# A change to a kernel

A Trainium2 kernel in Tile. Each change is traced through the code before it is run; then its result is given, and at the end why.

## The inputs

From the reference program:

~~~python
D_MODEL = 1024
BATCH = 1
SEQ = 2048
DEPTH = 1
N_MIXERS = 2
EPS = 1e-6
GLA_HEADS = 4
GLA_DK = D_MODEL // 2 // GLA_HEADS
GLA_DV = D_MODEL // GLA_HEADS
GLA_GATE_RANK = 16
GLA_GATE_TAU = 16.0
GLA_CHUNK = 64
GLA_IN = 2 * GLA_HEADS * GLA_DK + GLA_HEADS * GLA_DV + GLA_GATE_RANK + GLA_HEADS * GLA_DV
MLA_HEADS = 8
MLA_NOPE = 128
MLA_ROPE = 64
MLA_V = D_MODEL // MLA_HEADS
MLA_Q_LORA = D_MODEL // 4
MLA_KV_LORA = D_MODEL // 8
MLA_IN = MLA_Q_LORA + MLA_KV_LORA + MLA_ROPE
MLA_SCALE = (MLA_NOPE + MLA_ROPE) ** -0.5
ROPE_THETA = 10000.0
Q_BLOCK = 128
MOE_GROUPS = 8
MOE_PER_GROUP = 8
MOE_EXPERTS = MOE_GROUPS * MOE_PER_GROUP
MOE_TOPK = 2
MOE_FF = D_MODEL // 4
MOE_BLOCK = 128
kernel_name = 'hybrid_gla_mla_hier_moe'
_drawn_inputs = setup_inputs
def setup_inputs(seed: int = 0) -> dict:
    key = jax.random.key(seed)
    ks = jax.random.split(key, 24)
    f32 = jnp.float32
    n_gla = (DEPTH + N_MIXERS - 1) // N_MIXERS
    n_mla = DEPTH // N_MIXERS
    def nrm(k, shape, fan_in):
        return jax.random.normal(k, shape, f32) * (fan_in ** -0.5)
    def gain(k, shape):
        return 1.0 + 0.1 * jax.random.normal(k, shape, f32)
    x = jax.random.normal(ks[0], (BATCH, SEQ, D_MODEL), f32)
    offsets = jax.random.randint(ks[1], (BATCH, 1), 0, 4096, dtype=jnp.int32)
    positions = offsets + jnp.arange(SEQ, dtype=jnp.int32)[None, :]
    return {
        'x': x,
        'positions': positions,
        'attn_norm': gain(ks[2], (DEPTH, D_MODEL)),
        'ffn_norm': gain(ks[3], (DEPTH, D_MODEL)),
        'final_norm': gain(ks[4], (D_MODEL,)),
        'gla_w_in': nrm(ks[5], (n_gla, D_MODEL, GLA_IN), D_MODEL),
        'gla_w_gate': nrm(ks[6], (n_gla, GLA_GATE_RANK, GLA_HEADS * GLA_DK), GLA_GATE_RANK),
        'gla_b_gate': 0.1 * jax.random.normal(ks[7], (n_gla, GLA_HEADS * GLA_DK), f32),
        'gla_out_norm': gain(ks[8], (n_gla, GLA_DV)),
        'gla_w_o': nrm(ks[9], (n_gla, GLA_HEADS * GLA_DV, D_MODEL), GLA_HEADS * GLA_DV),
        'mla_w_in': nrm(ks[10], (n_mla, D_MODEL, MLA_IN), D_MODEL),
        'mla_q_norm': gain(ks[11], (n_mla, MLA_Q_LORA)),
        'mla_w_uq': nrm(ks[12], (n_mla, MLA_Q_LORA, MLA_HEADS, MLA_NOPE + MLA_ROPE), MLA_Q_LORA),
        'mla_kv_norm': gain(ks[13], (n_mla, MLA_KV_LORA)),
        'mla_w_uk': nrm(ks[14], (n_mla, MLA_KV_LORA, MLA_HEADS, MLA_NOPE), MLA_KV_LORA),
        'mla_w_uv': nrm(ks[15], (n_mla, MLA_KV_LORA, MLA_HEADS, MLA_V), MLA_KV_LORA),
        'mla_w_o': nrm(ks[16], (n_mla, MLA_HEADS * MLA_V, D_MODEL), MLA_HEADS * MLA_V),
        'moe_w_group': nrm(ks[17], (DEPTH, D_MODEL, MOE_GROUPS), D_MODEL),
        'moe_w_expert': nrm(ks[18], (DEPTH, D_MODEL, MOE_EXPERTS), D_MODEL),
        'moe_w1': nrm(ks[19], (DEPTH, MOE_EXPERTS, D_MODEL, MOE_FF), D_MODEL),
        'moe_w3': nrm(ks[20], (DEPTH, MOE_EXPERTS, D_MODEL, MOE_FF), D_MODEL),
        'moe_w2': nrm(ks[21], (DEPTH, MOE_EXPERTS, MOE_FF, D_MODEL), MOE_FF),
    }
def setup_inputs(seed=0):
    import zlib
    import numpy as np
    out = dict(_drawn_inputs(seed))
    spreads = {}
    factors = {}
    for name, (base, spread) in spreads.items():
        noise = np.random.default_rng([zlib.crc32(name.encode()), seed]).standard_normal(out[name].shape)
        drawn = base * np.exp(spread * noise) if base else spread * noise
        out[name] = __import__('jax').numpy.asarray(drawn.astype(out[name].dtype))
    for name, factor in factors.items():
        out[name] = (out[name] * factor).astype(out[name].dtype)
    return out
~~~

## The kernel

This version passes the check below. Parts that the changes do not touch are left out, as marked.

~~~python
from collections import deque
from contextlib import ExitStack
import numpy as np
import concourse.bass as bass
import concourse.tile as tile
from concourse import mybir
from concourse._compat import with_exitstack
from concourse.masks import make_identity
F32 = mybir.dt.float32
F32R = mybir.dt.float32r
BF16 = mybir.dt.bfloat16
I32 = mybir.dt.int32
U32 = mybir.dt.uint32
AF = mybir.ActivationFunctionType
OP = mybir.AluOpType
PSUM = bass.MemoryType.PSUM
DRAM = bass.MemoryType.DRAM
S = 2048
D = 1024
NT = S // 128
NK = D // 128
H = 4
DK = 128
DV = 256
RANK = 16
TAU = 16.0
EPS = 1e-6
CH = 64
MID = 32
BLK = 512
NB = S // BLK
E = 64
FF = 256
GR = 8
# ... lines 35 to 41 stand in the diff
XBS = 3
YS = 3
MERGE = 3
CAP = 96
ROWS = CAP // 16
MORE = 128
SLOTS = CAP + MORE * ((S + 12 - CAP + MORE - 1) // MORE)
NSENT = 4 * S
ORDER = [i % GR * (E // GR) + i // GR for i in range(E)]
NTAIL = 29
LN_EXP = "natural_log_exp_and_others"
def split(nc, hi, lo, src, scale=None, eng=None):
    eng = eng or nc.vector
    if scale is None:
        nc.scalar.activation(hi, src, AF.Copy)
        eng.tensor_tensor(lo, src, hi.bitcast(F32), op=OP.subtract)
    else:
        nc.scalar.activation(hi, src, AF.Copy, scale=scale)
        eng.scalar_tensor_tensor(lo, src, scale, hi.bitcast(F32), op0=OP.mult, op1=OP.subtract)
def mm3(nc, out, x, w, start, stop):
    nc.tensor.matmul(out, x[0], w[0], start=start, stop=False)
    nc.tensor.matmul(out, x[0], w[1], start=False, stop=False)
    nc.tensor.matmul(out, x[1], w[0], start=False, stop=stop)
def rsqrt_mean(nc, pool, ssq, n, width, tag):
    v = pool.tile([128, width], F32, name=tag + "v")
    nc.vector.tensor_scalar(v, ssq, 1.0 / n, EPS, op0=OP.mult, op1=OP.add)
    y = pool.tile([128, width], F32, name=tag + "y")
    nc.scalar.activation(y, v, AF.Ln)
    nc.scalar.activation(y, y, AF.Exp, scale=-0.5)
    t = pool.tile([128, width], F32, name=tag + "t")
    nc.vector.tensor_tensor(t, y, y, op=OP.mult)
    nc.vector.tensor_tensor(t, t, v, op=OP.mult)
    nc.vector.tensor_scalar(t, t, -0.5, 1.5, op0=OP.mult, op1=OP.add)
    nc.vector.tensor_tensor(y, y, t, op=OP.mult)
    return y
def big_tile(big, dtype=F32R):
    return big.tile([128, D], dtype, name="big")
class Slots:
    def __init__(self):
        self.pools, self.owner = [], {}
    def add(self, pool, n):
        self.pools.append([pool, n])
    def tile(self, dtype=F32R):
        for p in self.pools:
            if p[1]:
                p[1] -= 1
                t = big_tile(p[0], dtype)
                self.owner[id(t)] = (p, t)
                return t
        raise AssertionError("no slot is free")
    def free(self, *tiles):
        for t in tiles:
            self.owner.pop(id(t))[0][1] += 1
    def room(self):
        return sum(p[1] for p in self.pools)
def phase_gla(tc, c, a, s, big, ep):
    nc = tc.nc
    with ExitStack() as ctx:
        one = ctx.enter_context(tc.tile_pool(name="g_one", bufs=1, side="right", reuse_waits="tile"))
        wk = ctx.enter_context(tc.tile_pool(name="g_wk", bufs=1, side="right", reuse_waits="tile"))
        vp = ctx.enter_context(tc.tile_pool(name="g_vp", bufs=6, side="right", reuse_waits="tile"))
        sm = ctx.enter_context(tc.tile_pool(name="g_sm", bufs=2, side="right", reuse_waits="tile"))
        ps = ctx.enter_context(tc.tile_pool(name="g_ps", bufs=1, space=PSUM, reuse_waits="tile"))
        ident = c["ident"]
        warm = ps.tile([128, BLK], F32, name="misc", bufs=2)
        for _ in range(11):
            nc.tensor.matmul(warm[:, 0:128], c["ones"], c["ones"], start=True, stop=True)
        g_attn = one.tile([128, NK], F32, name="g_attn")
        nc.scalar.dma_start(g_attn, a["attn_norm"].rearrange("(k p) -> p k", p=128), allow_slow_non_contiguous=True)
        WQ, WV, HT, halves = {}, {}, {}, {}
        def raw_wqk(h, j):
            r = big_tile(big, F32)
            nc.sync.dma_start(r, a["w_qk"][h, :, j * D:(j + 1) * D])
            return r
        def raw_wvr(h, j):
            r = big_tile(big, F32)
            nc.sync.dma_start(r, a["w_vr"][h, :, j * D:(j + 1) * D])
            return r
        def split_w(raw, first, width, store, h, parts=None, eng=None):
            if (h, first, width) not in halves:
                halves[h, first, width] = big_tile(big), big_tile(big)
            hi, lo = halves[h, first, width]
            for i in parts or range(D // width):
                sl = slice(i * width, (i + 1) * width)
                split(nc, hi[:, sl], lo[:, sl], raw[:, sl], g_attn[:, first + i:first + i + 1], eng)
                store[h, first + i] = (hi[:, sl], lo[:, sl])
        def raw_x(b, j):
            r = big_tile(big, F32)
            nc.sync.dma_start(r, a["xT"][b, :, j * D:(j + 1) * D])
            return r
        def split_x(b, j, raw, eng=None):
            hi, lo = big_tile(big), big_tile(big)
            split(nc, hi, lo, raw, eng=eng)
            HT[0, b, j] = (hi, lo)
        def store_x(b, j):
            hi, lo = HT[0, b, j]
            nc.sync.dma_start(s["hT"][b, j, 0], hi.bitcast(F32))
            nc.sync.dma_start(s["hT"][b, j, 1], lo.bitcast(F32))
        def load_x(h, b, j):
            hi, lo = big_tile(big), big_tile(big)
            nc.sync.dma_start(hi.bitcast(F32), s["hT"][b, j, 0])
            nc.sync.dma_start(lo.bitcast(F32), s["hT"][b, j, 1])
            HT[h, b, j] = (hi, lo)
        rx = {}
        def pieces(src, n):
            r = big_tile(big, F32)
            w = D // n
            return r, [lambda i=i: nc.sync.dma_start(r[:, i * w:(i + 1) * w], src[:, i * w:(i + 1) * w]) for i in range(n)]
        def split_half(b, j, raw, i):
            if i == 0:
                HT[0, b, j] = big_tile(big), big_tile(big)
            hi, lo = HT[0, b, j]
            sl = slice(i * BLK, (i + 1) * BLK)
            split(nc, hi[:, sl], lo[:, sl], raw[:, sl])
        for j in range(2):
            rw, lw = pieces(a["w_qk"][0, :, j * D:(j + 1) * D], 2)
            x0, l0 = pieces(a["xT"][0, :, 2 * j * D:(2 * j + 1) * D], 2)
            x1, l1 = pieces(a["xT"][0, :, (2 * j + 1) * D:(2 * j + 2) * D], 2)
            for f in (lw[0], l0[0], l0[1], lw[1], l1[0], l1[1]):
                f()
            for i, (xr, xj) in enumerate(((x0, 2 * j), (x1, 2 * j + 1))):
# ... lines 163 to 170 left out
        wg_raw, wa_raw = setup[:, 0:H * DK], setup[:, H * DK:H * DK + NK * RANK].rearrange("p (k r) -> p k r", r=RANK)
# ... lines 172 to 175 left out
        bias = big_tile(big, F32)
        nc.gpsimd.dma_start(bias[0:1, 0:H * DK], a["b_gate"])
# ... lines 178 to 180 left out
        wa = one.tile([128, NK, NA], F32R, name="wa")
# ... lines 182 to 193 left out
        def late_setup():
            nc.vector.tensor_tensor(wa_raw, wa_raw, g_attn[:, :, None].to_broadcast([128, NK, RANK]), op=OP.mult)
            split(nc, wa[:, :, 0:RANK], wa[:, :, 32:32 + RANK], wa_raw)
            for i in (64, 96):
                nc.scalar.activation(wa[:, :, i:i + RANK], wa_raw, AF.Copy)
            nc.scalar.activation(wg, wg_raw, AF.Copy)
            nc.vector.tensor_tensor(wg[96:NA], wg_raw[96:NA], wg[96:NA].bitcast(F32), op=OP.subtract)
            both = [bias[0:1, i * H * DK:(i + 1) * H * DK] for i in range(2)]
            hi = both[1].bitcast(F32R)
            nc.scalar.activation(hi, both[0], AF.Copy)
            nc.gpsimd.dma_start(wg[NA:NA + 1, :].bitcast(F32), both[1])
            nc.vector.tensor_tensor(both[0].bitcast(F32R), both[0], both[1], op=OP.subtract)
            nc.gpsimd.dma_start(wg[NA + 1:NA + 2, :].bitcast(F32), both[0])
# ... lines 207 to 212 left out
        rs2 = one.tile([128, NT], F32, name="rs2")
        rsh = one.tile([128, NT], F32, name="rsh")
        DG = {}
        XS = {}
        def load_stats(b, t):
            XS[b, t] = sm.tile([128, D], F32, name="xs") if b else big_tile(big, F32)
            nc.sync.dma_start(XS[b, t], a["x"][b * BLK + t * 128:b * BLK + (t + 1) * 128, :])
        def square(b, t):
            if t == 0:
                XS[b] = sm.tile([128, 4], F32, name="xssq")
            if b == 0 and t > 1:
                nc.vector.scalar_tensor_tensor(XS[b, t], XS[b, t], 1.0, XS[b, t], op0=OP.mult, op1=OP.mult,
                                               accum_out=XS[b][:, t:t + 1])
            else:
                nc.scalar.activation(XS[b, t], XS[b, t], AF.Square, accum_out=XS[b][:, t:t + 1])
        def stats(b):
            ssq = XS[b]
            ln_exp()
            r = rsqrt_mean(nc, sm, ssq, D, 4, "xr")
            sl = slice(4 * b, 4 * b + 4)
# ... lines 233 to 241 left out
        def proj_a_mm(b):
            dg = DG[b]
            p = ps.tile([128, BLK], F32, name="misc", bufs=2)
            for k in range(NK):
                hi, lo = xk(0, b, k)
                nc.tensor.matmul(p[0:NA, :], wa[:, k, :], hi, start=(k == 0), stop=False)
                nc.tensor.matmul(p[0:NA, :], wa[:, k, :], lo, start=False, stop=(k == NK - 1))
            bc = ps.tile([128, BLK], F32, name="misc", bufs=2)
# ... lines 250 to 252 left out
        def proj_a_out(b):
            p, bc = PA[b]
            blk = slice(b * BLK, (b + 1) * BLK)
            r = DG[b].rearrange("p t i -> p (t i)")
            nc.scalar.activation(r, bc, AF.Copy)
            nc.vector.tensor_tensor(p[0:NA, :], p[0:NA, :], r[0:NA], op=OP.mult)
            nc.scalar.activation(aT[0:NA, blk], p[0:NA, :], AF.Copy)
            lo = slice(64, 64 + RANK)
            nc.vector.tensor_tensor(aT[lo, blk], p[lo, :], aT[lo, blk].bitcast(F32), op=OP.subtract)
        def xk(h, b, k):
            hi, lo = HT[h, b, k // 2]
            sl = slice(k % 2 * BLK, (k % 2 + 1) * BLK)
            return hi[:, sl], lo[:, sl]
        Q, K, V, GT, G = {}, {}, {}, {}, {}
        def proj_qk(n, which, k0=0, k1=NK):
            h, b = divmod(n, NB)
            if k0 == 0:
                for w in which:
                    (Q, K)[w][n] = ps.tile([128, BLK], F32, name="pq" if w == 0 else "pk")
            for k in range(k0, k1):
                for w in which:
                    o = slice(w * DK, (w + 1) * DK)
                    hi, lo = WQ[h, k]
                    mm3(nc, (Q, K)[w][n], (hi[:, o], lo[:, o]), xk(h, b, k), k == 0, k == NK - 1)
        PV = {}
        def proj_vr(n, t, k0=0, k1=NK, tag="pvr"):
            h, b = divmod(n, NB)
            if k0 == 0:
                PV[n, t] = ps.tile([128, 512], F32, name=tag, bufs=2)
            sl = slice(t * 128, (t + 1) * 128)
            for k in range(k0, k1):
                hi, lo = xk(h, b, k)
                mm3(nc, PV[n, t], (hi[:, sl], lo[:, sl]), WV[h, k], k == 0, k == NK - 1)
        def proj_vr_out(n, t):
            h, b = divmod(n, NB)
            p = PV[n, t]
            col = slice(4 * b + t, 4 * b + t + 1)
# ... lines 290 to 293 left out
            nc.scalar.activation(g, p[:, DV:], AF.Tanh, scale=rsh[:, col])
            table[0] = None
            nc.vector.scalar_tensor_tensor(g, g, 1.0, p[:, DV:], op0=OP.add, op1=OP.mult)
# ... lines 297 to 299 left out
        def gates(n):
            h, b = divmod(n, NB)
            z = ps.tile([128, BLK], F32, name="misc", bufs=2)
# ... lines 303 to 306 left out
            nc.scalar.activation(t, t, AF.Exp, scale=-1.0)
            nc.scalar.activation(t, t, AF.Ln, bias=1.0)
            nc.vector.scalar_tensor_tensor(t, z, 0.0, t, op0=OP.min, op1=OP.subtract)
            g = wk.tile([128, BLK], F32, name="gt_g")
            nc.vector.tensor_tensor_scan(g, reset, t, 0.0, OP.mult, OP.add)
            G[n] = (t, g)
        def decays(n):
# ... lines 314 to 320 left out
            dec = sm.tile([128, NC], F32, name="dec")
            dec2 = sm.tile([128, NP], F32, name="dec2")
            nc.scalar.activation(eI, g, AF.Exp, scale=1.0 / TAU)
            nc.scalar.activation(dec, gc[:, :, CH - 1], AF.Exp, scale=1.0 / TAU)
            nc.vector.tensor_tensor(t3, gc, gc[:, :, MID:MID + 1].to_broadcast([128, NC, CH]), op=OP.subtract)
            nc.scalar.activation(qA, t, AF.Exp, scale=1.0 / TAU)
            nc.scalar.activation(kA, t, AF.Exp, scale=-1.0 / TAU)
            nc.vector.tensor_tensor(t3, gc[:, :, CH - 1:CH].to_broadcast([128, NC, CH]), gc, op=OP.subtract)
            nc.scalar.activation(eS, t, AF.Exp, scale=1.0 / TAU)
# ... lines 330 to 332 left out
        def products(n):
# ... lines 334 to 341 left out
            for half, x in ((0, 0), (1, 2)):
                nc.vector.scalar_tensor_tensor(qX[:, :, x, :], q4[:, :, half, :], sc, eI4[:, :, half, :],
                                               op0=OP.mult, op1=OP.mult)
            nc.vector.tensor_tensor(qX[:, :, 1, :], qX[:, :, 2, :], decp[:, :, 0:1].to_broadcast([128, NP, CH]), op=OP.mult)
            for half, x in ((0, 2), (1, 1)):
                nc.vector.tensor_tensor(kX[:, :, x, :], k4[:, :, half, :], eS4[:, :, half, :], op=OP.mult)
# ... lines 348 to 351 left out
        KS, AT, ST, OG, SSQ = {}, {}, {}, {}, {}
        def chunk1(n, p):
            qA, kA, qX, kX, qI, dec2 = G[n]
            m = ps.tile([128, BLK], F32, name="misc", bufs=2)
            sl = slice(p * 128, (p + 1) * 128)
# ... lines 357 to 359 left out
            ks = sm.tile([128, 2, 128], F32R, name="ks")
# ... lines 361 to 364 left out
            at = sm.tile([128, 2, 128], F32R, name="at")
            split(nc, at[:, 0, :], at[:, 1, :], f)
            AT[n, p] = at
        def chunk2(n, p):
# ... lines 369 to 371 left out
            at, ks, v = AT[n, p], KS[n, p], V[n, p]
            v2 = (v[:, 0, :], v[:, 1, :])
            pd = ps.tile([128, DV], F32, name="pd")
            mm3(nc, pd, (ks[:, 0, :], ks[:, 1, :]), v2, True, True)
            po = ps.tile([128, DV], F32, name="po")
            mm3(nc, po, (at[:, 0, :], at[:, 1, :]), v2, True, first)
# ... lines 378 to 416 left out
        def init_table():
# ... lines 418 to 421 left out
            left, at = SLOTS * E // 128, 0
            while left:
                n = min(left, D // 2)
                nc.sync.dma_start(s["table"][at:at + 128 * n].rearrange("(p n) w -> p n w", p=128), v[:, 0:n, :])
                left, at = left - n, at + 128 * n
# ... lines 427 to 623 left out
        for n in range(4, N):
# ... lines 625 to 630 left out
            if not nxt:
                ep.raw_wo(range(0, 4))
                ep.load_o(0)
                ep.load_o(1)
# ... lines 635 to 654 left out
            if not nxt:
                ep.split_wo(range(0, 2), pool)
# ... lines 657 to 674 left out
            if not nxt:
                ep.split_wo(range(2, 4), pool)
# ... lines 677 to 692 left out
        ep.raw_wo(range(4, NK))
        ep.load_x(0)
        ep.load_x(1)
        pm = {0: [ps.tile([128, 512], F32, name=t) for t in ("pq", "pk")],
              1: [ps.tile([128, 512], F32, name="pvr", bufs=2) for _ in range(2)]}
        ep.mm(pm[0], 0, 0, 2)
        step()
        ep.split_wo(range(4, 6), pool)
        ep.mm(pm[0], 0, 2, 4)
        epi_b(N - 2)
        ep.mm(pm[1], 1, 0, 2)
        step()
        ep.split_wo(range(6, 7), pool)
        ep.split_wo(range(7, 8))
        ep.mm(pm[1], 1, 2, 4)
# ... lines 708 to 710 left out
        ep.mm(pm[0], 0, 4, NK)
        ep.add(pm[0], 0)
        epi_b(N - 1)
        ep.mm(pm[1], 1, 4, NK)
        ep.add(pm[1], 1)
class OutProj:
    def __init__(self, tc, a, s, slots):
        self.nc, self.a, self.s, self.slots = tc.nc, a, s, slots
        self.raw, self.w, self.o, self.x1 = {}, {}, {}, {}
    def raw_wo(self, ks):
        for k in ks:
            self.raw[k] = self.slots.tile(F32)
            self.nc.sync.dma_start(self.raw[k], self.a["w_o"][k * 128:(k + 1) * 128, :])
    def split_wo(self, ks, eng=None):
        for k in ks:
            self.w[k] = self.slots.tile(), self.slots.tile()
            split(self.nc, *self.w[k], self.raw[k], eng=eng)
            self.slots.free(self.raw[k])
    def load_o(self, t):
        self.o[t] = self.slots.tile(), self.slots.tile()
        for i, x in enumerate(self.o[t]):
            self.nc.sync.dma_start(x.bitcast(F32), self.s["oT"][t, i])
# ... lines 733 to 753 stand in the diff
    nc = tc.nc
    with ExitStack() as ctx:
        sm = ctx.enter_context(tc.tile_pool(name="r_sm", bufs=2, side="right", reuse_waits="tile"))
        ps = ctx.enter_context(tc.tile_pool(name="r_ps", bufs=1, space=PSUM, reuse_waits="tile"))
        ident = c["ident"]
        wr = one.tile([128, NK, GR + E], F32, name="wr")
        nc.scalar.dma_start(wr, a["w_router"].rearrange("(k p) r -> p k r", p=128))
        gcol = one.tile([128, NK], F32, name="gcol")
        nc.scalar.dma_start(gcol, a["ffn_norm"].rearrange("(k p) -> p k", p=128), allow_slow_non_contiguous=True)
        gff = slots.tile(F32)
        nc.sync.dma_start(gff, bass.AP(tensor=a["ffn_norm"].tensor, offset=a["ffn_norm"].offset, ap=[[0, 128], [1, D]]))
        iota = one.tile([128, 128], F32, name="iota")
        nc.gpsimd.iota(iota, pattern=[[1, 128]], base=0, channel_multiplier=0, allow_small_or_imprecise_dtypes=True)
        slot = one.tile([128, CAP], F32, name="slot")
# ... lines 768 to 771 left out
        before = one.tile([128, 128], BF16, name="before")
        nc.gpsimd.tensor_scalar(before, diff, 0.0, None, op0=OP.is_gt)
        ones = one.tile([128, 128], BF16, name="onesb")
        nc.gpsimd.memset(ones, 1.0)
        seen = one.tile([128, E], BF16, name="seen")
        nc.gpsimd.memset(seen, 0.0)
        first = one.tile([1, E], F32, name="first")
        nc.gpsimd.iota(first.rearrange("p (a b c) -> p a b c", a=GR // 4, b=4), pattern=[[0, GR // 4], [4, 4], [0, E // GR]], base=0,
                       channel_multiplier=0, allow_small_or_imprecise_dtypes=True)
        nc.gpsimd.tensor_copy(seen[0:1, :], first)
        ent = one.tile([128, NT, 2, 2], I32, name="ent")
        nc.gpsimd.iota(ent[:, :, :, 0], pattern=[[128, NT], [0, 2]], base=0, channel_multiplier=1)
        spacer = one.tile([1, 1], F32, name="spacer")
# ... lines 785 to 794 stand in the diff
        def stat(t):
            h = slots.tile(F32)
            ssq = sm.tile([128, 1], F32, name="ssq")
            nc.scalar.activation(h, ep.x1[t], AF.Square, accum_out=ssq)
            X[t] = (h, rsqrt_mean(nc, sm, ssq, D, 1, "r"))
        def store(t):
            nc.sync.dma_start(s["X"][t * 128:(t + 1) * 128, :], ep.x1[t])
        def finish(t):
            add(t)
            stat(t)
            store(t)
        def norm(t):
            h, r = X[t]
# ... lines 808 to 828 stand in the diff
            mx = sm.tile([128, 2, 8], F32, name="mx")
            gi = sm.tile([128, 8], U32, name="gi")
            nc.vector.max(mx[:, 0, :], lg[:, 0:GR])
            nc.vector.max_index(gi, mx[:, 0, :], lg[:, 0:GR])
            gif = sm.tile([128, 1], F32, name="gif")
            nc.vector.tensor_copy(gif, gi[:, 0:1])
            pen = sm.tile([128, GR], F32, name="pen")
            nc.vector.tensor_scalar(pen, iota[:, :GR], gif, None, op0=OP.is_equal)
            nc.vector.tensor_scalar(pen, pen, 2 * BIG, -BIG, op0=OP.mult, op1=OP.add)
            le = sm.tile([128, E], F32, name="le")
            nc.vector.tensor_tensor(le.rearrange("p (g e) -> p g e", g=GR),
                                    lg[:, GR:].rearrange("p (g e) -> p g e", g=GR),
# ... lines 841 to 848 stand in the diff
            oh = sm.tile([128, 2, E], BF16, name="oh")
            for i in range(2):
# ... lines 851 to 864 stand in the diff
            nc.vector.tensor_scalar(p[:, 0:2], ex[:, 1, 0:2], rc[:, 1:2], None, op0=OP.mult)
            nc.vector.tensor_tensor(p[:, 2:3], p[:, 0:1], p[:, 1:2], op=OP.add)
            nc.vector.reciprocal(rc[:, 2:3], p[:, 2:3])
            nc.vector.tensor_scalar(ent[:, t, :, 1].bitcast(F32), p[:, 0:2], rc[:, 2:3], rc[:, 0:1], op0=OP.mult, op1=OP.mult)
        def place(t):
            address(t, rank(t))
            put(t)
        def rank(t):
            m, oh = R[t][:2]
            pr = ps.tile([128, 2 * E], F32, name="prk")[:, 0:E]
            nc.tensor.matmul(pr, before, m, start=True, stop=False)
            nc.tensor.matmul(pr, ones, seen, start=False, stop=True)
            pos = sm.tile([128, 2], F32, name="pos")
            pj = sm.tile([128, E], F32, name="pj")
            for i in range(2):
                nc.vector.scalar_tensor_tensor(pj, pr, 1.0, oh[:, i, :], op0=OP.mult, op1=OP.mult,
                                               accum_out=pos[:, i:i + 1])
            return pos
        ADDR = {}
        def address(t, pos):
            m, ef = R[t][0], R[t][2]
            ADDR[t] = one.tile([128, 2], I32, name=f"addr{t}") if t >= NT - MERGE else sm.tile([128, 2], I32, name="addr")
            nc.vector.scalar_tensor_tensor(ADDR[t], pos, float(E), ef, op0=OP.mult, op1=OP.add)
            nc.vector.tensor_tensor(seen, seen, m, op=OP.add)
        def put(t):
            addr = ADDR[t]
            for i in range(2):
                nc.gpsimd.memset(spacer, 0.0)
                st = nc.gpsimd.indirect_dma_start(
                    out=s["table"], out_offset=bass.IndirectOffsetOnAxis(ap=addr[:, i:i + 1], axis=0),
                    in_=ent[:, t, i, :], in_offset=None)
                for o in scat:
                    tc.declare_no_dep(st.ins, o.ins, reason="every slot is written once")
                scat.append(st)
        MG = {}
        def part(t, pos):
            oh = R[t][1]
            both = slots.tile(F32)
# ... lines 903 to 922 stand in the diff
        nc.gpsimd.iota(gone, pattern=[[128, MERGE]], base=S - 128 * MERGE - NSENT, channel_multiplier=1, allow_small_or_imprecise_dtypes=True)
        for t in (2, 3):
            ep.load_o(t)
            ep.load_x(t)
        L = NT - 1
        early = one.tile([CAP, E, 2], I32, name="early")
        nc.vector.tensor_tensor(wr, wr, gcol[:, :, None].to_broadcast([128, NK, GR + E]), op=OP.mult)
        for t in range(2):
            finish(t)
            norm(t)
        for t in range(2, L):
            tr = {2: (0,), 3: (1,)}.get(t, (t - 2, t - 1) if t == 4 else (t - 1,))
            out_proj(t, 0, 4)
            transpose(tr[0])
            out_proj(t, 4, 6)
            if len(tr) > 1:
                transpose(tr[1])
            out_proj(t, 6, NK)
            for x in tr:
                logits(x)
            if t + 2 < NT:
                ep.load_o(t + 2)
                ep.load_x(t + 2)
            for x in {2: (), 3: (0,), 4: (1,), 5: (2, 3)}.get(t, (t - 2,)):
                place(x)
            finish(t)
            if t >= 5:
                ex.fetch(min(t - 4, WIDE[0]))
            for x in tr:
                choose(x)
# ... lines 953 to 995 stand in the diff
            for t in range(NT - MERGE, NT):
                put(t)
        return rest
class Experts:
    def __init__(self, tc, a):
        self.nc, self.a = tc.nc, a
        self.slots, self.n = deque(), 0
        self.raw, self.w = {}, {}
        order = []
        for e in range(E + 1):
            order += [(e, 0), (e, 1), (e - 1, 2)]
        self.order = [x for x in order if 0 <= x[0] < E]
        self.fetched = self.done = 0
    def add(self, pool, n):
        self.slots.extend([pool] * n)
        self.n += n
    def tile(self, dtype):
        p = self.slots.popleft()
        return p.tile([128, W2], dtype, name="wide"), p
# ... lines 1015 to 1020 left out
    def split(self, e, j, late=None):
        r, p = self.raw.pop((e, j))
        (hi, ph), (lo, pl) = self.tile(F32R), self.tile(F32R)
        self.nc.scalar.activation(hi, r, AF.Copy)
# ... lines 1025 to 1029 left out
        self.w[e, j] = hi, lo, (ph, pl)
# ... lines 1031 to 1034 left out
def phase_moe(tc, c, a, s, ex, plan, rest):
    nc = tc.nc
    with ExitStack() as ctx:
        wk = ctx.enter_context(tc.tile_pool(name="m_wk", bufs=2, side="right", reuse_waits="tile"))
        ps = ctx.enter_context(tc.tile_pool(name="m_ps", bufs=1, space=PSUM, reuse_waits="tile"))
        left = ctx.enter_context(tc.tile_pool(name="wide_l", bufs=WIDE[1], side="left", reuse_waits="tile"))
        xp = ctx.enter_context(tc.tile_pool(name="m_x", bufs=1, side="left", reuse_waits="tile"))
        ex.add(left, WIDE[1])
        ident = c["ident"]
        tok = s["tok"]
        xbs = [xp.tile([128, D], F32, name=f"xb{i}") for i in range(XBS)]
        spacer = wk.tile([1, 2], F32, name="spacer2", bufs=1)
        scat = []
        XT, HID, UP, HT, PD, Y = {}, {}, {}, {}, {}, {}
        def gather(e):
            if e >= E:
                return
            if e < XBS:
                nc.gpsimd.memset(xbs[e][0:CAP, :], 0.0)
            nc.gpsimd.indirect_dma_start(
                out=xbs[e % XBS][0:CAP, :], out_offset=None, in_=s["h"],
                in_offset=bass.IndirectOffsetOnAxis(ap=tok[:, ORDER[e]:ORDER[e] + 1], axis=0),
                bounds_check=S - 1, oob_is_err=False)
        def xtrans(e):
            if e >= E:
                return
            p = ps.tile([128, NK, 128], F32, name="ptr")
            x = xbs[e % XBS]
            for k in range(NK):
                nc.tensor.transpose(p[:, k, 0:CAP], x[0:CAP, k * 128:(k + 1) * 128], ident[0:CAP, 0:CAP])
            hi, lo = (xp.tile([128, NK, CAP], F32R, name=n, bufs=2) for n in ("xhi", "xlo"))
            split(nc, hi, lo, p[:, :, 0:CAP])
            XT[e] = hi, lo
        def up(e, j):
            if j == 0:
                UP[e] = ps.tile([128, 512], F32, name="pu", bufs=2)
            hi, lo = XT[e]
            whi, wlo = ex.use(e, j)
            for i in range(4):
                k = 4 * j + i
                ws = slice(i * 512, (i + 1) * 512)
                mm3(nc, UP[e][0:CAP, :], (hi[:, k, :], lo[:, k, :]), (whi[:, ws], wlo[:, ws]), k == 0, k == NK - 1)
        def act(e):
            g = wk.tile([128, FF], F32, name="sg", bufs=1)
            nc.scalar.activation(g[0:CAP], UP[e][0:CAP, 0:FF], AF.Silu)
            HID[e] = wk.tile([128, FF], F32, name="hid")
            nc.vector.tensor_tensor(HID[e][0:CAP], g[0:CAP], UP[e][0:CAP, FF:], op=OP.mult)
        def htrans(e):
            p = ps.tile([128, 2, 128], F32, name="pht")
            for k in range(2):
                nc.tensor.transpose(p[:, k, 0:CAP], HID[e][0:CAP, k * 128:(k + 1) * 128], ident[0:CAP, 0:CAP])
            ht = wk.tile([128, 2, 2, 128], F32R, name="ht", bufs=1)
            split(nc, ht[:, 0, :, 0:CAP], ht[:, 1, :, 0:CAP], p[:, :, 0:CAP])
            HT[e] = ht
        def down_mm(e):
            PD[e] = ps.tile([128, D], F32, name="pd")
            ht, (whi, wlo) = HT[e], ex.use(e, 2)
            for k in range(2):
                for i in range(2):
                    ws = slice(k * D + i * 512, k * D + (i + 1) * 512)
                    mm3(nc, PD[e][0:CAP, i * 512:(i + 1) * 512], (ht[:, 0, k, 0:CAP], ht[:, 1, k, 0:CAP]),
                        (whi[:, ws], wlo[:, ws]), k == 0, k == 1)
        def down(e):
            Y[e] = xp.tile([128, D], F32, name="y", bufs=YS)
            nc.scalar.activation(Y[e][0:CAP, :], PD[e][0:CAP, :], AF.Copy, scale=s["gate"][:, ORDER[e]:ORDER[e] + 1])
        def scatter(e):
            st = nc.gpsimd.indirect_dma_start(
                out=s["X"], out_offset=bass.IndirectOffsetOnAxis(ap=tok[:, ORDER[e]:ORDER[e] + 1], axis=0),
                in_=Y[e][0:CAP, :], in_offset=None, bounds_check=S - 1, oob_is_err=False, compute_op=OP.add)
            for i, o in enumerate(scat):
                if i % GR != e % GR:
# ... lines 1106 to 1110 left out
        warm = ps.tile([128, 512], F32, name="pu", bufs=2)
        ex.fetch(ex.n - 4)
        for e in range(2):
            gather(e)
        ex.split(0, 0, after_gathers)
        for _ in range(WARM):
            nc.tensor.matmul(warm[:, 0:128], ident, ident, start=True, stop=True)
        ex.split(0, 1)
# ... lines 1119 to 1122 left out
        for e in range(E + 1):
# ... lines 1124 to 1133 left out
            if e + 1 < E:
                ex.split(e + 1, 0)
                ex.fetch(ex.n - PAIRS)
# ... lines 1137 to 1139 left out
            if e + 1 < E:
                ex.split(e + 1, 1)
                ex.fetch(ex.n - PAIRS)
            if live:
                ex.split(e, 2)
                ex.fetch(ex.n - PAIRS)
# ... lines 1146 to 1151 left out
def plan_more(tc, s, one):
    nc = tc.nc
    ci = one.tile([128, E], I32, name="ci")
    nc.vector.tensor_scalar(ci, s["counts"], float(MORE - 1 - CAP), None, op0=OP.add)
# ... lines 1156 to 1158 left out
    on = one.tile([128, E], F32, name="on")
    nc.vector.memset(on, 1.0)
    end = one.tile([128, E], F32, name="end")
    nc.vector.tensor_tensor_scan(end, on, more, 0.0, OP.mult, OP.add)
# ... lines 1163 to 1168 left out
    nc.vector.scalar_tensor_tensor(junk, past, 1.0, on, op0=OP.mult, op1=OP.mult, accum_out=acc[:, 0:1])
    nc.vector.scalar_tensor_tensor(junk, past, 1.0, more, op0=OP.mult, op1=OP.mult, accum_out=acc[:, 1:2])
    todo = one.tile([128, 2], I32, name="todo")
    nc.vector.tensor_scalar(todo[:, 0:1], acc[:, 0:1], float(E - 1), None, op0=OP.min)
    nc.vector.tensor_scalar(todo[:, 1:2], acc[:, 1:2], -1.0, row, op0=OP.mult, op1=OP.add)
# ... lines 1174 to 1180 left out
def phase_more(tc, c, a, s, slots):
    nc = tc.nc
    with ExitStack() as ctx:
        ps = ctx.enter_context(tc.tile_pool(name="o_ps", bufs=1, space=PSUM, reuse_waits="tile"))
# ... lines 1185 to 1191 left out
        with tc.For_i(0, n, 1) as i:
            SP = [mybir.EngineType.SP]
            e = nc.values_load(tl[0:1, bass.ds(i * 2, 1)], engines=SP, min_val=0, max_val=E - 1)
            b = nc.values_load(tl[0:1, bass.ds(i * 2 + 1, 1)], engines=SP, min_val=0, max_val=(SLOTS - CAP) // MORE - 1)
            for k in range(6):
                nc.sync.dma_start(w[k], a["w_moe"][bass.ds(e, 1), k // 2, :, k % 2 * D:(k % 2 + 1) * D].rearrange("o p f -> p (o f)"))
            nc.sync.dma_start(tab, s["table"][CAP * E:].rearrange("(b p e) w -> b p e w", p=MORE, e=E)[
# ... lines 1199 to 1202 left out
            for j in range(2):
                p = ps.tile([128, 512], F32, name="p", bufs=2)
                for k in range(4):
                    nc.tensor.transpose(p[:, k * 128:(k + 1) * 128], x[:, (4 * j + k) * 128:(4 * j + k + 1) * 128], ident)
                nc.scalar.activation(xt[:, j * 512:(j + 1) * 512], p, AF.Copy)
            pu = ps.tile([128, 512], F32, name="pu")
            for k in range(NK):
                nc.tensor.matmul(pu, xt[:, k * 128:(k + 1) * 128], w[k // 2][:, k % 2 * 512:(k % 2 + 1) * 512],
                                 start=(k == 0), stop=(k == NK - 1))
            nc.scalar.activation(hid, pu[:, 0:FF], AF.Silu)
            nc.vector.tensor_tensor(hid, hid, pu[:, FF:], op=OP.mult)
            p = ps.tile([128, 256], F32, name="pt")
            for k in range(2):
                nc.tensor.transpose(p[:, k * 128:(k + 1) * 128], hid[:, k * 128:(k + 1) * 128], ident)
            nc.scalar.activation(ht, p, AF.Copy)
            for j in range(2):
                p = ps.tile([128, 512], F32, name="p", bufs=2)
# ... lines 1220 to 1222 left out
                nc.scalar.activation(y[:, j * 512:(j + 1) * 512], p, AF.Copy, scale=tab[:, 1:2].bitcast(F32))
            nc.gpsimd.indirect_dma_start(
                out=s["X"], out_offset=bass.IndirectOffsetOnAxis(ap=tab[:, 0:1], axis=0),
                in_=y, in_offset=None, bounds_check=S - 1, oob_is_err=False, compute_op=OP.add)
        slots.free(*w, *own)
def phase_tail(tc, c, a, s, slots, gf):
    nc = tc.nc
    GRP = 4
    with ExitStack() as ctx:
        sm = ctx.enter_context(tc.tile_pool(name="t_sm", bufs=2, side="right", reuse_waits="tile"))
        junk = [slots.tile(F32) for _ in range(2)]
        X, SS, R = {}, {}, {}
        def load(t):
            X[t] = slots.tile(F32)
            nc.sync.dma_start(X[t], s["X"][t * 128:(t + 1) * 128, :])
        def square(t):
            if t % GRP == 0:
                SS[t // GRP] = sm.tile([128, GRP], F32, name="ssq")
            nc.scalar.activation(junk[t % 2], X[t], AF.Square, accum_out=SS[t // GRP][:, t % GRP:t % GRP + 1])
        def root(g):
            v = sm.tile([128, GRP], F32, name="v")
            nc.vector.tensor_scalar(v, SS[g], 1.0 / D, EPS, op0=OP.mult, op1=OP.add)
            y = sm.tile([128, GRP], F32, name="r")
            nc.scalar.activation(y, v, AF.Ln)
            nc.scalar.activation(y, y, AF.Exp, scale=-0.5)
            R[g] = v, y
        def refine(g):
            v, y = R[g]
            u = sm.tile([128, GRP], F32, name="u")
            nc.vector.tensor_tensor(u, y, y, op=OP.mult)
            nc.vector.tensor_tensor(u, u, v, op=OP.mult)
            nc.vector.tensor_scalar(u, u, -0.5, 1.5, op0=OP.mult, op1=OP.add)
            nc.vector.tensor_tensor(y, y, u, op=OP.mult)
        def norm(t):
            g, i = divmod(t, GRP)
            nc.vector.scalar_tensor_tensor(X[t], X[t], R[g][1][:, i:i + 1], gf, op0=OP.mult, op1=OP.mult)
            nc.sync.dma_start(a["out"][t * 128:(t + 1) * 128, :], X[t])
        NG = NT // GRP
        for t in range(NT):
# ... lines 1262 to 1269 left out
        for g in range(NG):
            if g + 1 < NG:
                root(g + 1)
                for t in range((g + 2) * GRP, min((g + 3) * GRP, NT)):
# ... lines 1274 to 1279 left out
def trunk(ctx, tc, a):
    nc = tc.nc
    dram = ctx.enter_context(tc.tile_pool(name="dram", bufs=1, space=DRAM))
    s = {
        "hT": dram.tile([NB, NK // 2, 2, 128, D], F32, name="s_hT"),
        "oT": dram.tile([NT, 2, 128, D], F32, name="s_oT"),
        "h": dram.tile([S, D], F32, name="s_h"),
        "table": dram.tile([SLOTS * E, 2], I32, name="s_table"),
        "todo": dram.tile([128, 2], I32, name="s_todo"),
        "X": dram.tile([S, D], F32, name="s_X"),
    }
    consts = ctx.enter_context(tc.tile_pool(name="consts", bufs=1))
# ... lines 1292 to 1298 left out
    with ExitStack() as main:
        big = main.enter_context(tc.tile_pool(name="bigs", bufs=NBIG, side="left"))
        slots = Slots()
        slots.add(big, NBIG)
        ep = OutProj(tc, a, s, slots)
        phase_gla(tc, c, a, s, big, ep)
        plan = ctx.enter_context(tc.tile_pool(name="plan", bufs=1, side="right", reuse_waits="tile"))
        one = ctx.enter_context(tc.tile_pool(name="r_one", bufs=1, side="right", reuse_waits="tile"))
        right = ctx.enter_context(tc.tile_pool(name="wide_r", bufs=WIDE[0], side="right", reuse_waits="tile"))
        ex = Experts(tc, a)
# ... lines 1309 to 1311 left out
    with ExitStack() as main:
        big = main.enter_context(tc.tile_pool(name="tails", bufs=NTAIL, side="left", reuse_waits="tile"))
        slots = Slots()
# ... lines 1315 to 1352 left out
~~~

## The check

Each version is built for the chip and then run in the instruction-level simulator with its race detector on. The run must end, and the outputs must be finite and agree with the reference within bounds. A version can fail by a data race, a semaphore race, a deadlock, NaN or inf, wrong values, a read of memory that it has not written, or a refusal by the build. The simulator fills memory that was never written with NaN and refuses most reads of bytes that still belong to an earlier tile. Tile gives a tile its slot at its first write; tiles of one tag take their slots in the order in which the code first writes them, while other ready work may be reordered; a deadlock over slots is found when the kernel is built.

## Change 1, to the kernel above

~~~diff
--- before.py
+++ after.py
@@ -35,7 +35,7 @@
 BIG = 1.0e30
 NBIG = 30
 NA = 96 + RANK
-WARM = 14
+WARM = 28
 W2 = 2 * D
 WIDE = (9, 10)
 PAIRS = 8
@@ -733,21 +733,21 @@
     def load_x(self, t):
         self.x1[t] = self.slots.tile(F32)
         self.nc.sync.dma_start(self.x1[t], self.a["x"][t * 128:(t + 1) * 128, :])
-    def mm(self, pm, t, k0, k1):
+    def mm(self, pm, t, k0, k1, halves=(0, 1)):
         hi, lo = self.o[t]
         for k in range(k0, k1):
             sl = slice(k * 128, (k + 1) * 128)
             whi, wlo = self.w[k]
             for xo, w in ((hi, whi), (hi, wlo), (lo, whi)):
-                for i in range(2):
+                for i in halves:
                     self.nc.tensor.matmul(pm[i], xo[:, sl], w[:, i * 512:(i + 1) * 512],
                                           start=(k == 0 and w is whi and xo is hi), stop=(k == NK - 1 and xo is lo))
-            if t == NT - 1:
+            if t == NT - 1 and 1 in halves:
                 self.slots.free(whi, wlo)
-        if k1 == NK:
+        if k1 == NK and 1 in halves:
             self.slots.free(hi, lo)
-    def add(self, pm, t):
-        for i in range(2):
+    def add(self, pm, t, halves=(0, 1)):
+        for i in halves:
             sl = slice(i * 512, (i + 1) * 512)
             self.nc.vector.tensor_tensor(self.x1[t][:, sl], pm[i], self.x1[t][:, sl], op=OP.add)
 def phase_out(tc, c, a, s, slots, ep, ex, one):
@@ -785,10 +785,10 @@
         scat = []
         nc.scalar.preload_act_table_set(LN_EXP)
         PM, X, LG, HT, R = {}, {}, {}, {}, {}
-        def out_proj(t, k0, k1):
-            if k0 == 0:
+        def out_proj(t, k0, k1, halves=(0, 1)):
+            if t not in PM:
                 PM[t] = [ps.tile([128, 512], F32, name=f"pm{i}", bufs=2) for i in range(2)]
-            ep.mm(PM[t], t, k0, k1)
+            ep.mm(PM[t], t, k0, k1, halves)
         def add(t):
             if t in PM:
                 ep.add(PM[t], t)
@@ -808,21 +808,20 @@
             nc.vector.scalar_tensor_tensor(h, ep.x1[t], r, gff, op0=OP.mult, op1=OP.mult)
             nc.sync.dma_start(s["h"][t * 128:(t + 1) * 128, :], h)
             slots.free(h, ep.x1[t])
-        def transpose(t):
-            hT = slots.tile(F32)
-            for i in range(2):
+        def transpose(t, halves=(0, 1)):
+            hT = HT[t] = HT[t] if t in HT else slots.tile(F32)
+            for i in halves:
                 p = ps.tile([128, 512], F32, name="ptr", bufs=2)
                 for k in range(4):
                     kk = 4 * i + k
                     nc.tensor.transpose(p[:, k * 128:(k + 1) * 128], ep.x1[t][:, kk * 128:(kk + 1) * 128], ident)
                 nc.scalar.activation(hT[:, i * 512:(i + 1) * 512], p, AF.Copy)
-            HT[t] = hT
         def logits(t):
             pl = ps.tile([128, 2 * E], F32, name="pl")[:, 0:GR + E]
             for k in range(NK):
                 nc.tensor.matmul(pl, HT[t][:, k * 128:(k + 1) * 128], wr[:, k, :], start=(k == 0), stop=(k == NK - 1))
             LG[t] = sm.tile([128, GR + E], F32, name="lg")
-            nc.vector.tensor_scalar(LG[t], pl, X[t][1], None, op0=OP.mult)
+            nc.vector.tensor_copy(LG[t], pl)
             slots.free(HT[t])
         def choose(t):
             lg = LG[t]
@@ -841,8 +840,6 @@
                                     pen[:, :, None].to_broadcast([128, GR, E // GR]), op=OP.min)
             ei = sm.tile([128, 8], U32, name="ei")
             nc.vector.max(mx[:, 1, :], le)
-            neg = sm.tile([128, 2], F32, name="neg")
-            nc.vector.tensor_scalar(neg, mx[:, :, 0], -1.0, None, op0=OP.mult)
             nc.vector.max_index(ei, mx[:, 1, :], le)
             ef = sm.tile([128, 2], F32, name="ef")
             nc.vector.tensor_copy(ef, ei[:, 0:2])
@@ -851,14 +848,15 @@
                 nc.vector.tensor_scalar(oh[:, i, :], iota[:, :E], ef[:, i:i + 1], None, op0=OP.is_equal)
             m = sm.tile([128, E], BF16, name="m")
             nc.vector.tensor_tensor(m, oh[:, 0, :], oh[:, 1, :], op=OP.add)
-            R[t] = (m, oh, ef, mx, neg)
+            R[t] = (m, oh, ef, mx)
         def weigh(t):
-            mx, neg = R[t][3:]
-            lg = LG[t]
+            mx, lg, r = R[t][3], LG[t], X[t][1]
+            neg = sm.tile([128, 2], F32, name="neg")
+            nc.vector.tensor_scalar(neg, mx[:, :, 0], r, -1.0, op0=OP.mult, op1=OP.mult)
             ex = sm.tile([128, 2, 8], F32, name="ex")
             sums = sm.tile([128, 2], F32, name="sums")
-            nc.scalar.activation(ex[:, 0, :], lg[:, 0:GR], AF.Exp, bias=neg[:, 0:1], accum_out=sums[:, 0:1])
-            nc.scalar.activation(ex[:, 1, :], mx[:, 1, :], AF.Exp, bias=neg[:, 1:2], accum_out=sums[:, 1:2])
+            nc.scalar.activation(ex[:, 0, :], lg[:, 0:GR], AF.Exp, bias=neg[:, 0:1], scale=r, accum_out=sums[:, 0:1])
+            nc.scalar.activation(ex[:, 1, :], mx[:, 1, :], AF.Exp, bias=neg[:, 1:2], scale=r, accum_out=sums[:, 1:2])
             rc = sm.tile([128, 3], F32, name="rc")
             nc.vector.reciprocal(rc[:, 0:2], sums)
             p = sm.tile([128, 3], F32, name="p")
@@ -903,20 +901,21 @@
             rhs = both[:, 0:4 * E].rearrange("p (i w e) -> p i w e", i=2, w=2)
             at = both[:, 4 * E:4 * E + 2 * CAP].rearrange("p (i c) -> p i c", i=2)
             for i in range(2):
+                nc.scalar.activation(rhs[:, i, 0, :], oh[:, i, :], AF.Copy, scale=gone[:, t - NT + MERGE:t - NT + MERGE + 1])
                 nc.vector.tensor_scalar(at[:, i, :], slot, pos[:, i:i + 1], None, op0=OP.is_equal)
-                for w, v in enumerate((gone[:, t - NT + MERGE:t - NT + MERGE + 1], ent[:, t, i, 1:2].bitcast(F32))):
-                    nc.scalar.activation(rhs[:, i, w, :], oh[:, i, :], AF.Copy, scale=v)
             MG[t] = both, at, rhs
-        def merge(p, ts):
+        def part_gate(t):
+            oh, rhs = R[t][1], MG[t][2]
+            for i in range(2):
+                nc.scalar.activation(rhs[:, i, 1, :], oh[:, i, :], AF.Copy, scale=ent[:, t, i, 1:2].bitcast(F32))
+        def merge(p, w, ts):
             for t in ts:
                 both, at, rhs = MG[t]
                 for i in range(2):
-                    nc.tensor.matmul(p[0:CAP], at[:, i, :], rhs[:, i].rearrange("p w e -> p (w e)"),
+                    nc.tensor.matmul(p[0:CAP, w * E:(w + 1) * E], at[:, i, :], rhs[:, i, w, :],
                                      start=(t == NT - MERGE and i == 0), stop=(t == NT - 1 and i == 1))
-                slots.free(both)
-        def merged(p, early):
-            nc.vector.tensor_tensor(s["tok"], p[0:CAP, 0:E], early[:, :, 0], op=OP.add)
-            nc.vector.tensor_tensor(s["gate"], p[0:CAP, E:], early[:, :, 1].bitcast(F32), op=OP.add)
+                if w:
+                    slots.free(both)
         s["tok"] = one.tile([CAP, E], I32, name="tok")
         s["gate"] = one.tile([CAP, E], F32, name="gate")
         gone = one.tile([128, MERGE], F32, name="gone")
@@ -953,43 +952,57 @@
                 weigh(x)
             if t < L - 1:
                 norm(t)
-        out_proj(L, 0, 4)
+        out_proj(L, 0, 4, (0,))
         transpose(L - 1)
         norm(L - 1)
-        out_proj(L, 4, 6)
-        pos = rank(L - 2)
-        part(L - 2, pos)
+        out_proj(L, 4, NK, (0,))
+        pos2 = rank(L - 2)
+        part(L - 2, pos2)
+        part_gate(L - 2)
         logits(L - 1)
+        ep.add(PM[L], L, (0,))
+        hs, ssq = slots.tile(F32), sm.tile([128, 2], F32, name="ssq2")
+        half = [slice(i * 512, (i + 1) * 512) for i in range(2)]
+        nc.scalar.activation(hs[:, half[0]], ep.x1[L][:, half[0]], AF.Square, accum_out=ssq[:, 0:1])
         choose(L - 1)
-        out_proj(L, 6, NK)
+        out_proj(L, 0, 4, (1,))
         for b in range(ROWS):
             nc.sync.dma_start(early[b:CAP:ROWS], s["table"].rearrange("(p e) w -> p e w", e=E)[16 * b:16 * (b + 1)])
-        add(L)
+        transpose(L, (0,))
         weigh(L - 1)
-        address(L - 2, pos)
-        transpose(L)
-        stat(L)
-        pos = rank(L - 1)
-        hs = slots.tile(F32)
-        nc.vector.tensor_tensor(hs, ep.x1[L], gff, op=OP.mult)
-        slots.free(gff, X[L][0])
-        part(L - 1, pos)
+        address(L - 2, pos2)
+        out_proj(L, 4, 6, (1,))
+        pos1 = rank(L - 1)
+        out_proj(L, 6, NK, (1,))
+        nc.vector.tensor_tensor(hs[:, half[0]], ep.x1[L][:, half[0]], gff[:, half[0]], op=OP.mult)
+        ep.add(PM[L], L, (1,))
+        nc.scalar.activation(hs[:, half[1]], ep.x1[L][:, half[1]], AF.Square, accum_out=ssq[:, 1:2])
+        transpose(L, (1,))
+        nc.vector.tensor_tensor(hs[:, half[1]], ep.x1[L][:, half[1]], gff[:, half[1]], op=OP.mult)
+        ssum = sm.tile([128, 1], F32, name="ssum")
+        nc.vector.tensor_tensor(ssum, ssq[:, 0:1], ssq[:, 1:2], op=OP.add)
+        part(L - 1, pos1)
+        part_gate(L - 1)
+        X[L] = (None, rsqrt_mean(nc, sm, ssum, D, 1, "r"))
         logits(L)
         nc.scalar.activation(hs, hs, AF.Copy, scale=X[L][1])
+        nc.gpsimd.dma_start(s["h"][L * 128:(L + 1) * 128, :], hs)
+        nc.gpsimd.dma_start(s["X"][L * 128:(L + 1) * 128, :], ep.x1[L])
+        address(L - 1, pos1)
         last = ps.tile([128, 2 * E], F32, name="pl")
-        address(L - 1, pos)
-        nc.sync.dma_start(s["h"][L * 128:(L + 1) * 128, :], hs)
-        store(L)
-        slots.free(hs, ep.x1[L])
+        merge(last, 0, range(NT - MERGE, L))
         choose(L)
+        pos = rank(L)
+        part(L, pos)
+        merge(last, 0, (L,))
+        nc.vector.tensor_tensor(s["tok"], last[0:CAP, 0:E], early[:, :, 0], op=OP.add)
+        slots.free(gff, hs, ep.x1[L])
         weigh(L)
-        pos = rank(L)
-        merge(last, range(NT - MERGE, L))
-        part(L, pos)
-        merge(last, (L,))
-        merged(last, early)
+        part_gate(L)
+        merge(last, 1, range(NT - MERGE, NT))
+        nc.vector.tensor_tensor(s["gate"], last[0:CAP, E:], early[:, :, 1].bitcast(F32), op=OP.add)
         address(L, pos)
-        pc = ps.tile([128, 2 * E], F32, name="pl")[:, 0:E]
+        pc = ps.tile([128, 2 * E], F32, name="prk")[:, 0:E]
         nc.tensor.matmul(pc, ones, seen, start=True, stop=True)
         nc.vector.tensor_copy(s["counts"], pc)
         def rest():
~~~

### Trace

1. Hunks in order.
 - `WARM` goes from 14 to 28: more warm matmuls into one `pu` tile.
 - `OutProj.mm/add` gain `halves`; slots are freed only with half 1.
 - `out_proj` creates `PM[t]` when absent (tags pm0, pm1).
 - `transpose` takes halves and keeps `HT[t]`.
 - `logits` copies `pl` unscaled.
 - `choose` drops `neg`; `weigh` makes it, scaling by `X[t][1]` (tag `ry`).
 - `part` is split into `part` and `part_gate`; `merge` takes a column group w; `merged` goes.
 - The tail for L = 15 is reordered by halves, with new tags `ssq2` and `ssum`, two DMAs moved to gpsimd, and `pc` moved to tag `prk`.

2. Half-wise projection. `out_proj(L, 0, 4, (0,))` and `out_proj(L, 4, NK, (0,))` write pm[0], with start at k=0 on hi·hi and stop at k=7 on `xo is lo`. Half 1 runs 0–4, 4–6, 6–8 into pm[1], a separate bank, so neither start clears the other's bits. Weights and `o[15]` are freed only under `1 in halves`, after half 0 has read them. For t=2..14 the defaults apply, and the second call finds `t in PM`. `finish(0)` and `finish(1)` still find no PM entry.

3. Slot count (30) in the tail. Held on entry: w 16, gff 1, o[15] 2, x1[15] 1, x1[14] 1, h[14] 1 = 22. `transpose(14)` gives 23, `norm(14)` 21, `part(13)` 22, `logits(14)` 21, hs 22. Half 1's first four k free 8, leaving 14; HT[15] makes 15. The rest only falls or adds two parts. Each `both` is freed once, under `if w:`. No assertion can fire.

4. Stored values for L. `Square` puts junk into hs half 0 and ssq column 0; hs half 0 is then overwritten by x1·gff. Half 1 does the same after its add. `ssum` adds two written columns, `rsqrt_mean` uses n=D, and the final Copy scales all of hs. `transpose(L,(0,))` follows `ep.add(PM[L], L, (0,))`, and `(1,)` follows the second add. Both halves of HT[15] are written before `logits(L)`. The values agree with the old stat and norm.

5. Router algebra. Since r > 0, max and max_index of unscaled logits choose the same experts, and the ±1e30 penalty still dominates. `neg` = −mx·r and Exp(scale=r, bias=neg) give exp(r(l−max)), as before. Per-partition fp32 pointers for scale and bias are legal on ScalarE, and a pointer with an immediate is legal on VectorE.

6. Question: does the longer life of r overrun tag `ry`, with two buffers in `r_sm`? Formerly its last reads were logits and norm. Now `weigh(x)` reads it.
 - t=2: `finish(2)` writes r[2], the third `ry`, while r[0] is read by `weigh(0)` coded later.
 - t=3: r[3] needs r[1], held until `weigh(1)`, also coded later.
 - t=4: r[4] needs r[2], held until `weigh(2)`.
 - t=5: r[5] needs r[3], and `weigh(3)` is already coded; from here two are live.
 So three first writes must wait for later-coded work.

7. Is that wait a cycle? `weigh(0)` needs `choose(0)`, LG[0] and r[0]. LG[0] comes from `transpose(0)` and `logits(0)`, coded before `finish(2)`. The tags of choose and weigh (mx, gi, gif, pen, le, ei, ef, oh, m, neg, ex, sums, rc, p) are not written by `finish(2)`. So they are ready work that may pass the blocked Ln write. For t=3, `choose(1)` has second buffers. For t=4, lg[3] needs `weigh(1)`; ef[2] needs `place(0)` and ef[3] `place(1)`, both coded earlier. `choose(2)` and `weigh(2)` need nothing of finish(4). No `ry` write precedes its own releaser in the dependency graph, so the graph is acyclic. The residual doubt is whether the scheduler really sets the blocked write aside; reordering of other ready work allows it.

8. Other two-buffer tags in the tail. pos[15] needs pos[13], used last by `address(L - 2, pos2)`. oh[15] needs oh[13], used last by `part_gate(L - 2)`. m[15] needs m[13], also ending at that address. r[15] needs r[13], whose last reader is `weigh(13)` in trip 14. All are coded earlier.

9. Order of `seen`. `rank(13)` follows `place(12)` of trip 14; `address(13)` precedes `rank(14)`; `address(14)` precedes `rank(15)`; `address(15)` precedes the counts matmul. These read-after-write pairs on `seen` are intact.

10. Part and merge data. `part_gate(13)` reads ent written by `weigh(13)` in trip 14; `part_gate(14)` follows `weigh(14)`; `part_gate(15)` follows `weigh(15)`. Merge w=0 reads only `rhs[:, i, 0, :]` and `at`, both written by `part`. Nothing unwritten is read.

11. Question: do the two groups in `last` clear each other? Columns 0–63 and 64–127 share a bank, and the Trainium skill's PSUM page says a first matmul clears the written bits of the whole bank in its quadrants, not the data. Group 0 starts at t=13 and stops at t=15; group 1 starts afterwards. Could group 1's t=13 matmul, whose inputs are ready early, be hoisted before group 0's last? Between them stands `nc.vector.tensor_tensor(s["tok"], last[0:CAP, 0:E], ...)`. VectorE's access to that bank is serialised against TensorE both ways, so group 1 follows the read, which follows group 0. The tok data also stays after the bits clear.

12. Banks: pm0×2, pm1×2, ptr×2, pl, prk = 8, unchanged. `last` first writes pl after LG[15] is copied. `pc` takes prk after `rank(L)` is read, and is an ordinary start/stop matmul.

13. gpsimd DMAs of h and X for L: fp32 to fp32, SBUF to DRAM, legal on that queue. Later gathers and scatters touch the same DRAM tiles and get tracked waits; the printed no-dep declarations pair scatters only. Lines 1106–1110 and `after_gathers` are left out.

14. `early` still loads after the puts for t≤12 and before those in `rest`. The 28 warm matmuls are self-contained groups in one tile. SBUF grows by two tiny tags; the total cannot be formed.

15. Weighing: values, banks and counted slots hold. The riskiest new access is `weigh` reading `X[t][1]` past two later `ry` writes at t=2..4. It closes because `weigh(x)` depends only on `logits(x)`, `choose(x)` and r[x], none of which need the blocked write. If it fails, a build-found deadlock is likeliest. The forecast is a pass.

Verdict before the run: it passes the check (chance of passing: 75 in 100).

### Result

The version deadlocked.

~~~text
DeadlockException: Deadlock detected!
Tile ry_7145 (needed by I-7146, InstActivation from kernel.py::69) is waiting for a slot of tag 'ry' (without tag= or offset=, a tile's tag is its name) of pool 'r_sm' (bufs=2); all of that tag's slots are held by ry_7031, ry_7047.
If the tiles on a line above must be live at the same time, raise bufs= for their tag or give some of them another tag.
  line 1362, in kernel: with tile.TileContext(nc) as tc:
~~~

## Trying a fix

Step 6 found it. `ry_7145`, first written by line 69's Ln, is r[2]; by code order `ry_7031` and `ry_7047` are r[0] and r[1], kept for `weigh` calls coded after `finish(2)`. Three buffers cover trips 2 to 4 without reordering the code.

~~~diff
--- before.py
+++ after.py
@@ -63,8 +63,8 @@
     nc.tensor.matmul(out, x[0], w[1], start=False, stop=False)
     nc.tensor.matmul(out, x[1], w[0], start=False, stop=stop)
-def rsqrt_mean(nc, pool, ssq, n, width, tag):
+def rsqrt_mean(nc, pool, ssq, n, width, tag, **kw):
     v = pool.tile([128, width], F32, name=tag + "v")
     nc.vector.tensor_scalar(v, ssq, 1.0 / n, EPS, op0=OP.mult, op1=OP.add)
-    y = pool.tile([128, width], F32, name=tag + "y")
+    y = pool.tile([128, width], F32, name=tag + "y", **kw)
     nc.scalar.activation(y, v, AF.Ln)
     nc.scalar.activation(y, y, AF.Exp, scale=-0.5)
@@ -797,5 +797,5 @@
             ssq = sm.tile([128, 1], F32, name="ssq")
             nc.scalar.activation(h, ep.x1[t], AF.Square, accum_out=ssq)
-            X[t] = (h, rsqrt_mean(nc, sm, ssq, D, 1, "r"))
+            X[t] = (h, rsqrt_mean(nc, sm, ssq, D, 1, "r", bufs=3))
         def store(t):
             nc.sync.dma_start(s["X"][t * 128:(t + 1) * 128, :], ep.x1[t])
@@ -984,5 +984,5 @@
         part(L - 1, pos1)
         part_gate(L - 1)
-        X[L] = (None, rsqrt_mean(nc, sm, ssum, D, 1, "r"))
+        X[L] = (None, rsqrt_mean(nc, sm, ssum, D, 1, "r", bufs=3))
         logits(L)
         nc.scalar.activation(hs, hs, AF.Copy, scale=X[L][1])
~~~

With three `ry` buffers, r[2], r[3] and r[4] each find a slot whose last reader is coded earlier; later trips and the tail need at most two. The other tags keep their counts, and the first phase keeps its space. The cost is one small [128, 1] tile in `r_sm`; the SBUF total cannot be formed, and a second fault hidden in the reordered tail remains possible. A pass is likely. Chance of passing: 84 in 100.

The patched version passed the check.

The run confirms that three `ry` buffers suffice; it was not run on a chip. The patch cures the fault, adds no order and gives up one small tile of space in `r_sm`. In the forecast, "r[2], r[3] and r[4] each find a slot whose last reader is coded earlier" is false of r[2]: it takes the third slot, which has had no reader. The run does not show why the scheduler failed to reorder.

## Why change 1 failed

Rule, from the message: a first write waits for a free slot of its tag, and `ry` in `r_sm` has two.

Before the change `r` was last read by `norm` and by `logits`, `nc.vector.tensor_scalar(LG[t], pl, X[t][1], None, op0=OP.mult)`. Both stood ahead of the write that needed the slot: trip t=2 runs `logits(0)` before `finish(2)`. The build never got `weigh(0)` past the blocked Ln, likely because its Exps stand behind that Ln in ScalarE's code order; the message does not name this.

On a chip. The build stops while the instructions are being ordered, so no program exists and nothing reaches a chip.

The trace in hindsight. Step 6 named the right tag and trips and counted three first writes with later-coded releasers. Step 7 went wrong: "So they are ready work that may pass the blocked Ln write." It assumed that because reordering may happen, it would happen here, and it tested only data and slot dependences. It did not weigh that the blocked Ln and the Exps of `weigh` are on the same engine, with the Ln first in the code, which is the likely obstacle.

The printed order was enough to raise the alarm: `finish(t)` stands above `choose(x)` and `weigh(x)`, and the old readers of `r` all came before the next write that needed their slot. Step 7 stated its "residual doubt" and step 15 still forecast a pass, while naming the failure that came.

The recounts in steps 3, 8 and 12 hold for change 1. The patch alters only the `ry` item of step 8: with three buffers r[15] takes over the slot of r[12], whose `weigh` is also coded earlier.

To carry over. When a change moves a tile's last read later, count the live tiles of its tag in code order at each first write. If the read that frees a slot is coded after the write that needs it, here on the same engine, do not rely on reordering to save it.
